# Weight supply reworked: split weight halves of the middle slots saved to DRAM in the first block and reloaded in later blocks

A Trainium2 kernel in raw Bass, reviewed for correctness before it was run.

## The reference

~~~python
import jax, jax.numpy as jnp
from jax import lax
import numpy as np
D_MODEL = 1024
BATCH = 1
SEQ = 4096
DEPTH = 1
CHUNK = 64
GLA_WIDTH = D_MODEL // 2
GLA_HEADS = 4
GLA_DV = GLA_WIDTH // GLA_HEADS
GLA_DK = GLA_DV // 2
GLA_KW = GLA_HEADS * GLA_DK
GLA_LOWRANK = 16
GLA_GATE_NORM = 16.0
HG_WIDTH = D_MODEL // 2
HG_EXPAND = 128
HG_HEADS = HG_WIDTH // HG_EXPAND
HG_DK = HG_EXPAND
HG_DV = HG_WIDTH // HG_HEADS
IN_WIDTHS = [GLA_KW, GLA_KW, GLA_WIDTH, GLA_WIDTH, GLA_LOWRANK,
             HG_WIDTH, HG_WIDTH, HG_WIDTH, HG_WIDTH, 2 * D_MODEL]
IN_TOTAL = int(sum(IN_WIDTHS))
IN_SPLITS = [int(s) for s in np.cumsum(IN_WIDTHS)[:-1]]
EPS = 1e-6
LB_FLOOR = 1e-30
kernel_name = "hybrid_gla_hgrn2_chunk_causal_adaln"
def rms_norm(x, w):
    xf = x.astype(jnp.float32)
    y = xf * lax.rsqrt(jnp.mean(xf * xf, axis=-1, keepdims=True) + EPS)
    return (y * w.astype(jnp.float32)).astype(x.dtype)
def chunk_gated_state(q, k, v, log_decay):
    B, S, H, dk = q.shape
    dv = v.shape[-1]
    N = S // CHUNK
    qc = q.reshape(B, N, CHUNK, H, dk)
    kc = k.reshape(B, N, CHUNK, H, dk).astype(jnp.float32)
    vc = v.reshape(B, N, CHUNK, H, dv).astype(jnp.float32)
    G = jnp.cumsum(log_decay.reshape(B, N, CHUNK, H, dk).astype(jnp.float32), axis=2)
    G_end = G[:, :, -1]
    k_dec = kc * jnp.exp(G_end[:, :, None] - G)
    dS = jnp.einsum('bnlhk,bnlhv->nbhkv', k_dec, vc)
    A = jnp.exp(jnp.transpose(G_end, (1, 0, 2, 3)))
    def step(S_prev, inp):
        a, d = inp
        S_new = a[..., None] * S_prev + d
        return S_new, S_new
    S0 = jnp.zeros((B, H, dk, dv), jnp.float32)
    _, S_all = lax.scan(step, S0, (A, dS))
    o = jnp.einsum('bnlhk,nbhkv->bnlhv', qc.astype(jnp.float32), S_all)
    return o.reshape(B, S, H, dv).astype(v.dtype)
def setup_inputs(seed: int = 0) -> dict:
    key = jax.random.key(seed)
    ks = jax.random.split(key, 16)
    D = D_MODEL
    nrm = jax.random.normal
    f32 = jnp.float32
    return {
        "x": nrm(ks[0], (BATCH, SEQ, D), f32),
        "c": nrm(ks[1], (BATCH, D), f32),
        "norm_w": 1.0 + 0.02 * nrm(ks[2], (DEPTH, D), f32),
        "ada_w": nrm(ks[3], (DEPTH, D, 3 * D), f32) * D ** -0.5,
        "ada_b": 0.02 * nrm(ks[4], (DEPTH, 3 * D), f32),
        "w_in": nrm(ks[5], (DEPTH, D, IN_TOTAL), f32) * D ** -0.5,
        "gla_wa2": nrm(ks[6], (DEPTH, GLA_LOWRANK, GLA_KW), f32) * GLA_LOWRANK ** -0.5,
        "gla_ba": 0.1 * nrm(ks[7], (DEPTH, GLA_KW), f32),
        "gla_norm_w": 1.0 + 0.02 * nrm(ks[8], (DEPTH, GLA_DV), f32),
        "hgrn_gamma": nrm(ks[9], (DEPTH, HG_WIDTH), f32),
        "hgrn_norm_w": 1.0 + 0.02 * nrm(ks[10], (DEPTH, HG_DV), f32),
        "merge_b": 0.02 * nrm(ks[11], (DEPTH, 2 * D), f32),
        "w_up_gla": nrm(ks[12], (DEPTH, GLA_WIDTH, D), f32) * GLA_WIDTH ** -0.5,
        "w_up_hgrn": nrm(ks[13], (DEPTH, HG_WIDTH, D), f32) * HG_WIDTH ** -0.5,
        "w_out": nrm(ks[14], (DEPTH, D, D), f32) * D ** -0.5,
        "final_norm_w": 1.0 + 0.02 * nrm(ks[15], (D,), f32),
    }
def reference(x, c, norm_w, ada_w, ada_b, w_in, gla_wa2, gla_ba, gla_norm_w, hgrn_gamma,
              hgrn_norm_w, merge_b, w_up_gla, w_up_hgrn, w_out, final_norm_w):
    B, S, _ = x.shape
    sm = jax.nn.softmax(hgrn_gamma.astype(jnp.float32), axis=0)
    lower_bounds = jnp.cumsum(sm, axis=0) - sm[0]
    c_act = jax.nn.silu(c)
    for l in range(DEPTH):
        mod = c_act @ ada_w[l] + ada_b[l]
        shift, scale, gate = jnp.split(mod, 3, axis=-1)
        h = rms_norm(x, norm_w[l]) * (1.0 + scale[:, None]) + shift[:, None]
        p = h @ w_in[l]
        gq, gk, gv, gz, glr, hq, hf, hi, hz, mg = jnp.split(p, IN_SPLITS, axis=-1)
        log_a = jax.nn.log_sigmoid((glr @ gla_wa2[l] + gla_ba[l]).astype(jnp.float32)) / GLA_GATE_NORM
        o_g = chunk_gated_state(
            (gq * GLA_DK ** -0.5).reshape(B, S, GLA_HEADS, GLA_DK),
            gk.reshape(B, S, GLA_HEADS, GLA_DK),
            gv.reshape(B, S, GLA_HEADS, GLA_DV),
            log_a.reshape(B, S, GLA_HEADS, GLA_DK))
        o_g = rms_norm(o_g, gla_norm_w[l]) * jax.nn.silu(gz.reshape(B, S, GLA_HEADS, GLA_DV))
        o_g = o_g.reshape(B, S, GLA_WIDTH)
        lb = jnp.clip(lower_bounds[l], 0.0, 1.0 - 1e-6)
        zf = hf.astype(jnp.float32)
        log_f = jnp.logaddexp(jnp.log(jnp.maximum(lb, LB_FLOOR)),
                              jnp.log1p(-lb) + jax.nn.log_sigmoid(zf))
        k_h = ((1.0 - lb) * jax.nn.sigmoid(-zf)).astype(x.dtype)
        o_h = chunk_gated_state(
            (jax.nn.silu(hq) * HG_DK ** -0.5).reshape(B, S, HG_HEADS, HG_DK),
            k_h.reshape(B, S, HG_HEADS, HG_DK),
            hi.reshape(B, S, HG_HEADS, HG_DV),
            log_f.reshape(B, S, HG_HEADS, HG_DK))
        o_h = rms_norm(o_h, hgrn_norm_w[l]) * jax.nn.silu(hz.reshape(B, S, HG_HEADS, HG_DV))
        o_h = o_h.reshape(B, S, HG_WIDTH)
        g_a, g_b = jnp.split(jax.nn.sigmoid(mg + merge_b[l]), 2, axis=-1)
        m = g_a * (o_g @ w_up_gla[l]) + g_b * (o_h @ w_up_hgrn[l])
        x = x + gate[:, None] * (m @ w_out[l])
    return rms_norm(x, final_norm_w)
_drawn_inputs = setup_inputs
def setup_inputs(seed=0):
    import zlib
    import numpy as np
    out = dict(_drawn_inputs(seed))
    spreads = {}
    factors = {'norm_w': 4.44,
     'gla_ba': 2.875,
     'gla_norm_w': 8.0,
     'hgrn_norm_w': 8.0,
     'merge_b': 8.0,
     'final_norm_w': 2.846}
    for name, (base, spread) in spreads.items():
        noise = np.random.default_rng([zlib.crc32(name.encode()), seed]).standard_normal(out[name].shape)
        drawn = base * np.exp(spread * noise) if base else spread * noise
        out[name] = __import__('jax').numpy.asarray(drawn.astype(out[name].dtype))
    for name, factor in factors.items():
        out[name] = (out[name] * factor).astype(out[name].dtype)
    return out
~~~

## The kernel before

This version passed the check below.

Parts that the change does not touch are left out, as marked.

~~~python
import concourse.bass as bass
from concourse import mybir
from contextlib import ExitStack
P = 128
D = 1024
KT = D // P
T = 512
NT = T // P
CHUNK = 64
NC_BLK = T // CHUNK
LR = 16
GKW = 256
GW = GKW + LR
HEADS = 4
EPS = 1e-6
RAW, RING = 4, 3
SLOT_W = 4 * GW
F0, GK0, I0, GV0, GQ0, HQ0, GZ0, HZ0, MG0 = 0, 4, 6, 10, 14, 16, 20, 24, 28
MG_SLOT, UP_SLOT, _s = {}, {}, MG0
for _j in range(KT):
    for _g in range(2):
        MG_SLOT[_s] = (_j, _g)
# ... lines 23 to 29 left out
SLOTS = OUT0 + 14
FEAT = [0, 4, 1, 5, 2, 6, 3, 7]
PRODUCTS = [("m", 0, 0, 0, True), ("m", 1, 0, 1, True), ("m", 1, 1, 2, True), ("s", 1, 1, 1, True),
            ("s", 0, 0, 0, False), ("s", 1, 0, 1, False), ("s", 0, 1, 0, False)]
B11, B21, T4, T1, T2, B22, T3 = 0, 2, 4, 6, 8, 10, 12
PIECES = 14
BANK_READ = {3: 2, 4: 4, 5: 8, 6: 10}
ADDS = {3: [(1, 0, 0, 0, 0), (1, 1, 1, 0, 0)],
# ... lines 38 to 40 left out
        9: [(0, 0, 0, 1, 0), (0, 1, 1, 1, 0)],
        11: [(1, 0, 0, 1, 9), (1, 1, 1, 1, 10)],
        13: [(0, 0, 2, 0, 5), (0, 0, 2, 1, 7), (0, 1, 3, 0, 6), (0, 1, 3, 1, 8)]}
ROWS_DONE = (11, 12, 14, 16)
UP_AT = {j: s for s, j in UP_SLOT.items()}
MG_AT = {v: s for s, v in MG_SLOT.items()}
STEP_AT = [GZ0 + i for i in range(8)]
OG_AT = [24, 24, 25, 26, 28, 28, 29, 29]
OT_AT = [28, 28, 28, 28, 29, 29, 30, 30]
XSQ_AT = [40, 40, 43, 44]
XR_AT = 48
X_SCALE_AT = [49, 60, 65, 65]
H_HIGH_AT = [49, 61, 65, 65]
H_LOW_AT = [50, 62, 65, 65]
assert SLOTS == 66 and SLOTS % RING == 0
RAW_AT = [s % RAW if s < 20 else (s - 20) % 3 if s < 26 else (s - 26) % RAW for s in range(SLOTS)]
RAW_NTH = [RAW_AT[:s].count(RAW_AT[s]) for s in range(SLOTS)]
RAW_NEXT = [next(n for n in range(s + 1, 2 * SLOTS) if RAW_AT[n % SLOTS] == RAW_AT[s]) for s in range(SLOTS)]
ADA_DVE = [5, 5, 6, 6, 8, 8]
ACT_LINKS, DVE_LINKS = 14, 19
def slot_width(s):
    return SLOT_W if GK0 <= s < I0 else 1024
class Signal:
    def __init__(self, sem, per, head=0):
        self.sem, self.per, self.head = sem, per, head
    def at(self, b, n):
        return b * self.per + (self.head + n)
def build(nc, x, xt, mod_in, cols, rows, w_stream, ada, out):
    fp32, f32r = mybir.dt.float32, mybir.dt.float32r
    ALU, ACT, AX = mybir.AluOpType, mybir.ActivationFunctionType, mybir.AxisListType
    NB = x.shape[0] // T
    ctx = ExitStack()
    with ctx:
        base = nc.sbuf_base
        top = [(base + 31) // 32 * 32]
        def sb(name, shape, dt, at=None):
            size = 4
            for n in shape[1:]:
                size *= n
            if at is None:
                at = top[0]
                top[0] = (at + size + 31) // 32 * 32
            return nc.alloc_sbuf_tensor_at(name, shape, dt, offset=at)
        def here():
            return top[0]
        def sem(name):
            return ctx.enter_context(nc.semaphore(name))
        def signal(name, per, head=0):
            return Signal(sem(name), per, head)
        h_at = here()
# ... lines 91 to 167 left out
        x_ss = sb("x_ss", [P, NT], fp32)
        x_rs = sb("x_rs", [P, NT], fp32)
        y_ss = sb("y_ss", [P, NT], fp32)
        y_rs = sb("y_rs", [P, NT], fp32)
        assert top[0] <= nc.sbuf_usable_end, (top[0], nc.sbuf_usable_end)
        def bank(name):
            return ctx.enter_context(nc.psum_tensor(name, [P, 512], fp32))
        A = [bank(f"A{i}") for i in range(4)]
        F = [bank(f"F{i}") for i in range(2)]
        R = [bank(f"R{i}") for i in range(2)]
        F_BANK = F + A[2:4]
        OUT_BANK = [A[0:2], A[2:4], F]
        O_BANK = {4: F[0], 5: F[1], 6: F[1], 7: R[0]}
        Y_BANK = [F[0], F[1], R[0], R[1]]
        OT_BANK = A + R + A[0:2]
        raw_in = [signal(f"raw_in{r}", RAW_AT.count(r) * 16) for r in range(RAW)]
        pieces = nc.dram_tensor("pieces", [PIECES, P, 1024], fp32, kind="Internal").ap()
        w_hi_done = signal("w_hi_done", SLOTS)
        w_split = signal("w_split", SLOTS)
        slot_done = signal("slot_done", SLOTS)
        a_done = signal("a_done", 18)
        f_copied = signal("f_copied", 4)
        gk_copied = signal("gk_copied", 4)
        i_copied = signal("i_copied", 4)
        gv_copied = signal("gv_copied", 4)
        z_sig = signal("z_sig", 8)
        z_used = signal("z_used", 8)
        gq_used = signal("gq_used", 2)
        hq_sig = signal("hq_sig", 4)
        hq_used = signal("hq_used", 4)
        mg_used = signal("mg_used", 16, 16)
        up_used = signal("up_used", 8)
        m_hi_done = signal("m_hi_done", 8)
        m_split = signal("m_split", 8)
# ... lines 202 to 249 left out
            sem("c_ready"), sem("mod_ready"))
        gla_open = sem("gla_open")
        act_pre, dve_pre, pool_pow = sem("act_pre"), sem("dve_pre"), sem("pool_pow")
        def wait_tile(eng, b, group, t, s):
            if t < 3:
                eng.wait_ge(a_done.sem, a_done.at(b, 3 * group + t + 1))
            else:
                eng.wait_ge(slot_done.sem, slot_done.at(b, s + 1))
        def pair(j, first):
            return gates[:, j - 2, :, :] if first and j >= 2 else xf[:, j % 2, :, :]
        def xy(t):
            return xy_[t // 2][:, t % 2, :]
        block = ctx.enter_context(nc.Block())
        @block.sync
        def _(sp):
            def load_w(s):
                r = RAW_AT[s]
                src = pieces[s - OUT0, :, :] if s >= OUT0 else w_stream[s, :, 0:slot_width(s)]
                sp.dma_start(w_raw[:, r, 0:slot_width(s)], src).then_inc(raw_in[r].sem, 16)
            def load_x(nb, t):
                sp.dma_start(xn[:, t % 2, :],
                             x[bass.ds(nb * T + t * P, P), :]).then_inc(xn_in[t % 2].sem, 16)
            def load_first_x(t):
                sp.dma_start(x_first[:, t, :], x[t * P:(t + 1) * P, :]).then_inc(first_x_in[t], 16)
            def load_pair(nb, j, first=False):
                sp.dma_start(pair(j, first), xt[bass.ds(nb * P, P), j * 2 * T:(j + 1) * 2 * T]
                             .rearrange("p (k n) -> p k n", k=2)).then_inc(
                                 first_xf_in[j] if first else xf_in[j % 2].sem, 16)
            def load_ada(n):
                for half in range(2):
                    ks = slice(4 * half, 4 * half + 4)
                    sp.dma_start(ada_w[n][:, ks, :], ada[n, :, half * 2048:(half + 1) * 2048]
                                 .rearrange("p (k n) -> p k n", k=4)).then_inc(ada_in[n][half], 16)
            def load_row(dst, at, signals=const_in):
                sp.dma_start(dst, rows[0:1, at:at + dst.shape[1]].partition_broadcast(P)
                             .rearrange("p a n -> p (a n)")).then_inc(signals, 16)
            sp.sem_inc(out_stored.sem, 64)
            sp.dma_start(col[:, :], cols[:, :]).then_inc(col_in, 16)
            load_ada(0)
            load_row(row_bc[:, 0, :], 0, gamma_in)
# ... lines 290 to 300 left out
            load_w(3)
            sp.wait_ge(x_sq.sem, x_sq.at(0, 4))
            load_ada(4)
            load_row(gate_bc[:, :], 1792 + 2 * D, gate_b_in)
            load_row(ba_bc, 512)
            load_row(fnw_bc[:, :], 768)
            for t in range(NT):
                sp.dma_start(wa2[32 * t:32 * t + LR, :], mod_in[:, :]).then_inc(const_in, 16)
            def store_out(b, since):
                for t in range(NT):
                    sp.wait_ge(y_ready.sem, y_ready.at(b, since + t + 1))
                    sp.dma_start(out[bass.ds(b * T + (since + t) * P, P), :], xy(t)).then_inc(out_stored.sem, 16)
            def body(b, last, first=False):
                for s in range(SLOTS):
                    if first and s == 0:
                        sp.wait_ge(ada_pe, 4)
                        sp.wait_ge(modT, 4)
                        load_ada(5)
                    if not (last and RAW_NEXT[s] >= SLOTS):
                        sp.wait_ge(w_split.sem, w_split.at(b, s + 1))
                        if RAW_NEXT[s] == OUT0:
                            sp.wait_ge(pieces_out, PIECES * 16)
                        load_w(RAW_NEXT[s] % SLOTS)
                    if s in (37, 38) and not last:
                        load_x(b + 1, s - 37)
                    if s == 43 and not last:
                        for t in (2, 3):
                            sp.wait_ge(x_sq.sem, x_sq.at(b + 1, t - 1))
                            load_x(b + 1, t)
                    if s in (50, 51) and not last:
                        sp.wait_ge(x_sq.sem, x_sq.at(b + 1, s - 47))
                        load_pair(b + 1, s - 50)
                    if s in (54, 65) and not last:
                        n = 1 if s == 54 else 2
                        sp.wait_ge(h_split.sem, h_split.at(b + 1, n))
                        load_pair(b + 1, n + 1)
                    if s in (54, 56):
                        if s == 54:
                            sp.wait_ge(up_used.sem, up_used.at(b, 8))
                        for t in (0, 1) if s == 54 else (2, 3):
                            if s == 56:
                                sp.wait_ge(s_lo_done.sem, s_lo_done.at(b, t - 1))
                            sp.dma_start(xy(t), x[bass.ds(b * T + t * P, P), :]).then_inc(xy_in[t // 2].sem, 16)
                    if s == 3 and not first:
                        store_out(b, -NT)
                if last:
                    store_out(b, 0)
            for b in range(NB):
                body(b, b == NB - 1, first=(b == 0))
            sp.wait_ge(out_stored.sem, out_stored.at(NB, 0))
        @block.gpsimd
        def _(pool):
            links = [0]
            def link(ins):
                links[0] += 1
                ins.then_inc(pool_link, 1)
                pool.wait_ge(pool_link, links[0])
            link(nc.gpsimd.memset(ident[:, :], 0.0))
            link(nc.gpsimd.affine_select(out=ident[:, :], in_=ident[:, :], compare_op=ALU.not_equal, fill=1.0,
# ... lines 360 to 376 left out
            pw = [0]
            def inverse_root(dst, src, ready):
                k = dst.shape[1]
                nc.gpsimd.tensor_tensor(dst, src, eps_t[:, 0:k], ALU.add).then_inc(pool_pow, 1)
                pw[0] += 1
                pool.wait_ge(pool_pow, pow_base(pw[0]))
                nc.gpsimd.tensor_tensor(dst, dst, mhalf[:, 0:k], ALU.pow).then_inc(ready.sem, 1)
            pow_base = lambda n: n
            def x_tile(nb, t):
                pool.wait_ge(x_sq.sem, x_sq.at(nb, t + 1))
                inverse_root(x_rs[:, t:t + 1], x_ss[:, t:t + 1], x_rstd)
            for t in range(NT):
                x_tile(0, t)
            head = pw[0]
            PER = 8 + 2 * NT
            def out_pieces():
                G = nc.gpsimd.tensor_tensor
# ... lines 394 to 398 left out
                def store(i, piece):
                    stored[0] += 1
                    pool.dma_start(pieces[piece, :, :], w_b[:, i, :]).then_inc(pieces_out, 16)
                def gated(i, q):
                    pool.wait_ge(b_in[i], 16 * (q + 1))
# ... lines 404 to 406 left out
                for q in range(2):
                    if q == 0:
                        pool.wait_ge(ada_pe, 5)
                    else:
                        pool.wait_ge(pieces_out, 16 * stored[0])
                    for i, part in ((0, 0), (2, 2), (3, 6), (1, 4)):
                        pool.dma_start(w_b[:, i, :], w_stream[OUT0 + part + q, :, 0:1024]).then_inc(b_in[i], 16)
                    if q == 0:
                        pool.wait_ge(mg_used.sem, 16)
# ... lines 416 to 418 left out
                    gated(1, q)
                    pool.wait_ge(pieces_out, 16 * stored[0])
                    done(G(w_b[:, 0, :], w_b[:, 1, :], w_b[:, 0, :], ALU.subtract))
                    store(0, T1 + q)
# ... lines 423 to 429 left out
            def m_sums(b, jp):
                G = nc.gpsimd.tensor_tensor
# ... lines 432 to 435 left out
                pool.wait_ge(m_link.sem, m_link.at(b, 3 * jp + 1))
                G(a[:, late], a[:, early], a[:, late], ALU.subtract).then_inc(m_link.sem, 1)
                pool.wait_ge(m_link.sem, m_link.at(b, 3 * jp + 2))
                G(a[:, early], c[:, late], a[:, early], ALU.subtract).then_inc(m_link.sem, 1)
                pool.wait_ge(m_link.sem, m_link.at(b, 3 * jp + 3))
                G(c[:, early], c[:, early], a[:, early], ALU.subtract).then_inc(s_sum.sem, 1)
            def body(b, last, first=False):
                nonlocal pow_base
# ... lines 444 to 457 left out
                for t in range(NT):
                    pool.wait_ge(y_sq.sem, y_sq.at(b, t + 1))
                    inverse_root(y_rs[:, t:t + 1], y_ss[:, t:t + 1], y_rstd)
            for b in range(NB):
                body(b, b == NB - 1, first=(b == 0))
        @block.scalar
        def _(act):
            AF = nc.scalar.activation
            link_at = [None, 0, 0]
            def link(ins):
                link_at[1] += 1
                ins.then_inc(act_link, 1)
                act.wait_ge(act_link, link_at[0] * ACT_LINKS + (link_at[2] + link_at[1])
                            if link_at[0] is not None else link_at[1])
            def split_hi(b, s):
                r = RAW_AT[s]
                act.wait_ge(raw_in[r].sem, raw_in[r].at(b, (RAW_NTH[s] + 1) * 16))
                n = slot_width(s)
                AF(w_hi[:, s % RING, 0:n], w_raw[:, r, 0:n], ACT.Copy).then_inc(w_hi_done.sem, 1)
            def x_square(nb, t, first=False):
                if first:
                    act.wait_ge(first_x_in[t], 16)
                else:
                    act.wait_ge(xn_in[t % 2].sem, xn_in[t % 2].at(nb, (t // 2 + 1) * 16))
                if t:
                    act.wait_ge(x_sq.sem, x_sq.at(nb, t))
                link(AF(h_tmp[:, :, :].rearrange("p a n -> p (a n)"), x_first[:, t, :] if first else xn[:, t % 2, :],
                        ACT.Square, scale=D ** -0.5, accum_out=x_ss[:, t:t + 1]))
                nc.scalar.activation(small[:, 0:1], x_ss[:, t:t + 1], ACT.Copy).then_inc(x_sq.sem, 1)
            def h_high(nb, j, first=False):
                act.wait_ge(x_scaled.sem, x_scaled.at(nb, j + 1))
                for kk in range(2):
                    k = 2 * j + kk
                    last = AF(h_hi[:, k, :], pair(j, first)[:, kk, :], ACT.Identity, bias=s_col[:, k:k + 1])
# ... lines 492 to 496 left out
            for n in range(4):
# ... lines 498 to 504 left out
                act.wait_ge(ada_pe, n + 1)
                AF(mod_row[:, n * 512:(n + 1) * 512], A[n][:, :], ACT.Copy).then_inc(mod_copied, 1)
            split_hi(0, 0)
            act.wait_ge(mod_ready, 1)
# ... lines 509 to 519 left out
            def y_square(b, t):
                act.wait_ge(y_add.sem, y_add.at(b, ROWS_DONE[t]))
                link(AF(h_tmp[:, :, :].rearrange("p a n -> p (a n)"), xy(t), ACT.Square, scale=D ** -0.5,
                        accum_out=y_ss[:, t:t + 1]))
                nc.scalar.activation(small[:, 1:2], y_ss[:, t:t + 1], ACT.Copy).then_inc(y_sq.sem, 1)
            def s_high(b, jp):
                if jp < 3:
# ... lines 527 to 530 left out
                AF(s_hi[:, two, :].rearrange("p k n -> p (k n)"), m_raw[:, two, :].rearrange("p k n -> p (k n)"),
                   ACT.Copy).then_inc(s_hi_done.sem, 1)
            def body(b, last):
                link_at[0], link_at[1] = b, 0
                for s in range(SLOTS):
                    if s == F0 + 3:
                        for t in range(NT):
                            wait_tile(act, b, 0, t, s)
                            AF(z_f[:, t, :], F_BANK[t][:, :], ACT.Copy).then_inc(f_copied.sem, 1)
                    if s == GK0 + 1:
                        for t in range(NT):
                            wait_tile(act, b, 1, t, s)
                            AF(lr[:, t, 0:LR], A[t][:, GKW:GW], ACT.Copy)
                            AF(gk[:, t, :], A[t][:, 0:GKW], ACT.Copy).then_inc(gk_copied.sem, 1)
                    if s == I0 + 3:
                        for t in range(NT):
                            wait_tile(act, b, 2, t, s)
                            AF(v_h[:, t, :], A[t][:, :], ACT.Copy).then_inc(i_copied.sem, 1)
                    if s == GV0 + 3:
                        for t in range(NT):
                            wait_tile(act, b, 3, t, s)
                            AF(v_g[:, t, :], A[t][:, :], ACT.Copy).then_inc(gv_copied.sem, 1)
                    for fam, at in ((0, GZ0 + 3), (1, HZ0 + 3)):
                        if s == at:
                            if fam:
                                act.wait_ge(og_ready.sem, og_ready.at(b, 4))
                            for t in range(NT):
# ... lines 558 to 560 left out
                                AF(v_g[:, t, :], A[t][:, :], ACT.Sigmoid).then_inc(z_sig.sem, 1)
                    act.wait_ge(slot_done.sem, slot_done.at(b, s + 1))
                    if GQ0 <= s < HQ0:
                        n = s - GQ0
                        AF(q_g[:, n, :], F[n % 2][:, :], ACT.Copy, scale=0.125).then_inc(gq_used.sem, 1)
                    if HQ0 <= s < GZ0:
                        n = s - HQ0
                        if n >= 2:
                            act.wait_ge(hq_used.sem, hq_used.at(b, n - 1))
                        AF(gates[:, 0, n % 2, :], F[n % 2][:, :], ACT.Sigmoid).then_inc(hq_sig.sem, 1)
                    if s in MG_SLOT:
                        j, g = MG_SLOT[s]
                        if j >= 2 and g == 0:
                            act.wait_ge(m_split.sem, m_split.at(b, j - 1))
                        AF(gates[:, j % 2, g, :], F[g][:, :], ACT.Sigmoid,
                           bias=merge_b[:, g * KT + FEAT[j]:g * KT + FEAT[j] + 1]).then_inc(mg_used.sem, 1)
                    if not (last and s + RING >= SLOTS):
                        split_hi(b if s + RING < SLOTS else b + 1, (s + RING) % SLOTS)
                    if s in UP_SLOT:
                        j = UP_SLOT[s]
                        act.wait_ge(up_used.sem, up_used.at(b, j + 1))
                        AF(m_hi[:, j, :], m_raw[:, j, :], ACT.Copy).then_inc(m_hi_done.sem, 1)
                    for jp, at in ((0, OUT0 - 1), (1, OUT0 - 1), (2, OUT0), (3, OUT0 + 1)):
                        if s == at:
                            s_high(b, jp)
                    if s == OUT0 + 12:
                        for t in (0, 1):
                            y_square(b, t)
                    if s == 4:
                        act.wait_ge(f_copied.sem, f_copied.at(b, 4))
                        link(AF(flat(t1), flat(z_f), ACT.Abs))
                    if s == 5:
                        link(AF(flat(t1), flat(t1), ACT.Exp, scale=-1.0))
# ... lines 594 to 600 left out
                    if s == 7:
                        act.wait_ge(lrT_done.sem, lrT_done.at(b, 1))
                        act.wait_ge(out_stored.sem, out_stored.at(b, 0))
                        AF(lrT[:, :], R[0][:, 0:P], ACT.Copy).then_inc(lrT_copied.sem, 1)
                    if s == 12:
                        act.wait_ge(log_f_ready.sem, log_f_ready.at(b, 1))
                        AF(flat(lf_hi), flat(z_f), ACT.Copy).then_inc(lf_hi_done.sem, 1)
                    if s == 13:
                        act.wait_ge(log_a_ready.sem, log_a_ready.at(b, 1))
                        AF(flat(la_hi), flat(y_g), ACT.Copy).then_inc(la_hi_done.sem, 1)
                    if s == 11:
                        act.wait_ge(y_added.sem, y_added.at(b, 1))
# ... lines 613 to 637 left out
                    for i in range(8):
                        if s == STEP_AT[i] + 1:
                            fam, t = divmod(i, 4)
                            if i == 0:
                                act.wait_ge(out_stored.sem, out_stored.at(b, 0))
                                act.wait_ge(pieces_out, PIECES * 16)
                            act.wait_ge(o_done.sem, o_done.at(b, i + 1))
                            if fam == 0:
# ... lines 646 to 650 left out
                            else:
                                AF(o_tm[:, t, 512:1024], O_BANK[i][:, :], ACT.Copy).then_inc(o_copied.sem, 1)
                            act.wait_ge(o_copied.sem, o_copied.at(b, i + 1))
                            if i:
# ... lines 655 to 676 left out
                        for t in (2, 3):
                            y_square(b, t)
                assert last or link_at[1] == ACT_LINKS, f"ACT_LINKS {link_at[1]}"
            for b in range(NB):
                body(b, b == NB - 1)
        @block.vector
        def _(dve):
            V = nc.vector
            link_at = [None, 0, 0]
            def link(ins):
                link_at[1] += 1
                ins.then_inc(dve_link, 1)
                dve.wait_ge(dve_link, link_at[0] * DVE_LINKS + (link_at[2] + link_at[1])
                            if link_at[0] is not None else link_at[1])
            def split_lo(b, s):
                dve.wait_ge(w_hi_done.sem, w_hi_done.at(b, s + 1))
                n = slot_width(s)
                V.tensor_tensor(w_lo[:, s % RING, 0:n], w_raw[:, RAW_AT[s], 0:n],
                                w_hi[:, s % RING, 0:n].bitcast(fp32), ALU.subtract).then_inc(w_split.sem, 1)
            def root_diagonals(nb):
                dve.wait_ge(x_rstd.sem, x_rstd.at(nb, NT))
                for t in range(NT):
                    last = V.tensor_scalar(h_tmp[:, t, :], ident[:, :], x_rs[:, t:t + 1], None, ALU.mult)
                last.then_inc(x_diag.sem, 1)
            def x_scale(nb, j, first=False):
                tiles = pair(j, first)
                dve.wait_ge(first_xf_in[j] if first else xf_in[j % 2].sem,
                            16 if first else xf_in[j % 2].at(nb, (j // 2 + 1) * 16))
                if j == 0:
                    dve.wait_ge(xr_done.sem, xr_done.at(nb, 1))
                for kk in range(2):
                    k = 2 * j + kk
                    last = V.scalar_tensor_tensor(out=tiles[:, kk, :], in0=tiles[:, kk, :],
                                                  scalar=a_col[:, k:k + 1], in1=R[0][:, :],
# ... lines 711 to 745 left out
            dve.wait_ge(gamma_in, 16)
            V.tensor_tensor(c2, c1, c1, ALU.subtract).then_inc(dve_pre, 1)
            ada_partial(1)
            dve.wait_ge(act_pre, 2)
# ... lines 750 to 807 left out
            def body(b, last, first=False):
                link_at[0], link_at[1] = b, 0
                for s in range(SLOTS):
                    if s in (GZ0 + 3, HZ0 + 3):
                        fam = (s - GZ0) // 4
                        for t in range(NT):
                            dve.wait_ge(z_sig.sem, z_sig.at(b, 4 * fam + t + 1))
                            V.tensor_tensor(v_g[:, t, :], A[t][:, :], v_g[:, t, :],
                                            ALU.mult).then_inc(z_used.sem, 1)
                    dve.wait_ge(slot_done.sem, slot_done.at(b, s + 1))
                    if HQ0 <= s < GZ0:
                        n = s - HQ0
                        dve.wait_ge(hq_sig.sem, hq_sig.at(b, n + 1))
                        V.scalar_tensor_tensor(out=q_h[:, n, :], in0=F[n % 2][:, :], scalar=float(P) ** -0.5,
                                               in1=gates[:, 0, n % 2, :], op0=ALU.mult,
                                               op1=ALU.mult).then_inc(hq_used.sem, 1)
                    if s in UP_SLOT:
                        j = UP_SLOT[s]
                        dve.wait_ge(mg_used.sem, mg_used.at(b, 2 * j + 2))
                        for g in range(2):
                            ins = V.tensor_tensor(gates[:, j % 2, g, :], gates[:, j % 2, g, :],
                                                  A[2 * (j % 2) + g][:, :], ALU.mult)
                            if g:
                                link(ins)
                        V.tensor_tensor(m_raw[:, j, :], gates[:, j % 2, 0, :], gates[:, j % 2, 1, :],
                                        ALU.add).then_inc(up_used.sem, 1)
                    if s == SLOTS - 1:
                        bank_adds(b, s - OUT0)
                    if not (last and s + RING >= SLOTS):
                        split_lo(b if s + RING < SLOTS else b + 1, (s + RING) % SLOTS)
                    if first and s in (1, 3):
                        gate_partial(s // 2)
                    if first and s in (5, 7):
                        gate_column(s // 7)
                    if s in UP_SLOT:
                        dve.wait_ge(m_hi_done.sem, m_hi_done.at(b, j + 1))
                        V.tensor_tensor(m_lo[:, j, :], m_raw[:, j, :], m_hi[:, j, :].bitcast(fp32),
                                        ALU.subtract).then_inc(m_split.sem, 1)
                    if s == OUT0 - 1:
                        dve.wait_ge(m_split.sem, m_split.at(b, 8))
                        early, late = slice(0, T // 2), slice(T // 2, T)
                        one_, two_ = m_raw[:, 6, :], m_raw[:, 7, :]
                        for n, (to, x0, x1, op) in enumerate((
                                (two_[:, late], one_[:, late], two_[:, late], ALU.add),
                                (one_[:, late], one_[:, early], one_[:, late], ALU.subtract),
                                (one_[:, early], two_[:, late], one_[:, early], ALU.subtract))):
                            V.tensor_tensor(to, x0, x1, op).then_inc(sum_link.sem, 1)
                            dve.wait_ge(sum_link.sem, sum_link.at(b, n + 1))
                        V.tensor_tensor(two_[:, early], two_[:, early], one_[:, early],
                                        ALU.subtract).then_inc(last_sum.sem, 1)
                    for jp, at in ((0, OUT0), (1, OUT0), (2, OUT0 + 1), (3, OUT0 + 2)):
                        if s == at:
                            two = slice(2 * jp, 2 * jp + 2)
                            dve.wait_ge(s_hi_done.sem, s_hi_done.at(b, jp + 1))
                            V.tensor_tensor(s_lo[:, two, :], m_raw[:, two, :], s_hi[:, two, :].bitcast(fp32),
                                            ALU.subtract).then_inc(s_lo_done.sem, 1)
                    if s - OUT0 in ADDS and s < SLOTS - 1:
                        bank_adds(b, s - OUT0)
# ... lines 866 to 873 left out
                    if s == 8:
                        V.tensor_tensor(t1[:, :, :], z_f[:, :, :], over_tiles(c1, 512),
                                        ALU.subtract).then_inc(f_dve.sem, 1)
                        link(V.tensor_tensor(z_f[:, :, :], z_f[:, :, :], over_tiles(c1, 512), ALU.max))
                    if s == 11:
# ... lines 879 to 881 left out
                    if s == 12:
                        dve.wait_ge(lf_hi_done.sem, lf_hi_done.at(b, 1))
                        V.tensor_tensor(lf_lo[:, :, :], z_f[:, :, :], lf_hi[:, :, :].bitcast(fp32),
                                        ALU.subtract).then_inc(lf_split.sem, 1)
                    if s == 13:
                        dve.wait_ge(la_hi_done.sem, la_hi_done.at(b, 1))
                        V.tensor_tensor(la_lo[:, :, :], y_g[:, :, :], la_hi[:, :, :].bitcast(fp32),
                                        ALU.subtract).then_inc(la_split.sem, 1)
                    if s == 9:
                        dve.wait_ge(y_done.sem, y_done.at(b, 1))
# ... lines 892 to 894 left out
                    if s == 12:
                        dve.wait_ge(g_act.sem, g_act.at(b, 1))
                        V.scalar_tensor_tensor(out=y_g[:, :, :], in0=y_g[:, :, :], scalar=0.0, in1=t3[:, :, :],
                                               op0=ALU.min, op1=ALU.subtract).then_inc(log_a_ready.sem, 1)
                    if s in (14, 15):
                        for t in (0, 1) if s == 14 else (2, 3):
                            dve.wait_ge(grev_h_done.sem, grev_h_done.at(b, t + 1))
                            dve.wait_ge(a_h_exp.sem, a_h_exp.at(b, t + 1))
                            V.scalar_tensor_tensor(out=pk[:, t, :], in0=R[t % 2][:, :], scalar=keep[:, 0:1],
                                                   in1=pk[:, t, :], op0=ALU.mult,
                                                   op1=ALU.subtract).then_inc(grev_h_used.sem, 1)
                    if s == 17:
                        dve.wait_ge(kexp_g.sem, kexp_g.at(b, 2))
# ... lines 908 to 959 left out
                    for i in range(8):
                        if s == OT_AT[i]:
# ... lines 962 to 964 left out
                            V.scalar_tensor_tensor(
# ... lines 966 to 968 left out
                                in1=o_hi[:, 4 * fam:4 * fam + 4, frames].bitcast(fp32),
                                op0=ALU.mult, op1=ALU.subtract).then_inc(o_split.sem, 1)
                    if not last:
                        if s == XR_AT - 1:
# ... lines 973 to 989 left out
        def _(pe):
            mm, tr = nc.tensor.matmul, nc.tensor.transpose
            ADA_BANK = A + F
# ... lines 993 to 1024 left out
            PASSES = ((0, 0), (0, 1), (1, 0))
            h_, w_, o_, m_, s_ = (h_hi, h_lo), (w_hi, w_lo), (o_hi, o_lo), (m_hi, m_lo), (s_hi, s_lo)
            def token_major(b, s, part, parts, k_per, width, src, free, free_n=(1, 2, 3, 4), banks=A):
                if s < GK0:
                    pe.wait_ge(h_split.sem, h_split.at(b, s + 1))
                for t in range(NT):
# ... lines 1031 to 1041 left out
                    if t == NT - 1:
                        last.then_inc(slot_done.sem, 1)
                    elif part == parts - 1:
                        last.then_inc(a_done.sem, 1)
            def feature_major(b, s, dst):
                for k in range(KT):
                    for n, (iw, ia) in enumerate(PASSES):
                        last = mm(dst[:, :], w_[iw][:, s % RING, k * P:(k + 1) * P], h_[ia][:, k, :],
                                  start=(k == 0 and n == 0), stop=(k == KT - 1 and n == 2))
                last.then_inc(slot_done.sem, 1)
            def slot(b, s):
                if s == 19:
                    pe.wait_ge(a_h_in.sem, a_h_in.at(b, 64))
                    pe.wait_ge(a_g_in.sem, a_g_in.at(b, 64))
                    pe.wait_ge(kexp_g.sem, kexp_g.at(b, 2))
                pe.wait_ge(w_split.sem, w_split.at(b, s + 1))
                if s < GK0:
                    token_major(b, s, s - F0, 4, 2, 512, h_, y_add, (-11, -10, -5, -4), F_BANK)
                elif s < I0:
                    token_major(b, s, s - GK0, 2, 4, GW, h_, f_copied, (0, 0, 3, 4))
                elif s < GV0:
                    token_major(b, s, s - I0, 4, 2, 512, h_, gk_copied)
                elif s < GQ0:
                    token_major(b, s, s - GV0, 4, 2, 512, h_, i_copied)
                elif s < HQ0:
                    n = s - GQ0
                    if n == 0:
                        pe.wait_ge(y_added.sem, y_added.at(b, 1))
                    feature_major(b, s, F[n])
                elif s < GZ0:
                    n = s - HQ0
# ... lines 1073 to 1088 left out
                elif s in UP_SLOT:
# ... lines 1090 to 1094 left out
                    for g in range(2):
                        for k in range(HEADS):
                            for n, (iw, ia) in enumerate(PASSES):
                                kk = 4 * g + k
                                last = mm(A[2 * (j % 2) + g][:, :], w_[iw][:, s % RING, kk * P:(kk + 1) * P],
                                          o_[ia][:, kk, :], start=(k == 0 and n == 0),
                                          stop=(k == HEADS - 1 and n == 2))
                    last.then_inc(slot_done.sem, 1)
                else:
                    n, q = divmod(s - OUT0, 2)
# ... lines 1105 to 1116 left out
                    for tt in range(2):
                        at = half * (T // 2) + tt * P
                        for kk in range(2):
                            for n_, (ia, iw) in enumerate(PASSES):
                                last = mm(OUT_BANK[pair_][tt][:, :], src[ia][:, 2 * (2 * q + kk) + f, at:at + P],
                                          w_[iw][:, s % RING, kk * 512:(kk + 1) * 512],
                                          start=(fresh and q == 0 and kk == 0 and n_ == 0),
                                          stop=(q == 1 and kk == 1 and n_ == 2), skip_group_check=True)
                    last.then_inc(slot_done.sem, 1)
            def increments(b, i):
                fam, t = divmod(i, 4)
# ... lines 1128 to 1279 left out
def kernel(**inputs):
# ... lines 1281 to 1286 left out
    for name, a in layout(np, inp).items():
        a = np.ascontiguousarray(a)
        arrays[f"in_{name}"] = a
        aps[name] = nc.dram_tensor(f"in_{name}", a.shape, mybir.dt.from_np(a.dtype), kind="ExternalInput").ap()
    out = nc.dram_tensor("result", list(aps["x"].shape), mybir.dt.float32, kind="ExternalOutput").ap()
# ... lines 1292 to 1295 left out
~~~

## The change

Every block of 512 rows used to reload all 66 raw weight slots and split each into a rounded high half and a low remainder on ScalarE and VectorE. The change does that splitting for slots 3 to 51 only in block 0, stores both halves in an internal DRAM tensor, and in blocks 1 to 7 loads them by DMA straight into the `w_hi`/`w_lo` ring. Slots 0 to 2 and the output slots 52 to 65 still come from raw weights and are numbered by one running list, `USES`. The sync engine's other transfers are moved to suit its new pace.

~~~diff
--- before.py
+++ after.py
@@ -52,11 +52,17 @@
 X_SCALE_AT = [49, 60, 65, 65]
 H_HIGH_AT = [49, 61, 65, 65]
 H_LOW_AT = [50, 62, 65, 65]
 assert SLOTS == 66 and SLOTS % RING == 0
-RAW_AT = [s % RAW if s < 20 else (s - 20) % 3 if s < 26 else (s - 26) % RAW for s in range(SLOTS)]
-RAW_NTH = [RAW_AT[:s].count(RAW_AT[s]) for s in range(SLOTS)]
-RAW_NEXT = [next(n for n in range(s + 1, 2 * SLOTS) if RAW_AT[n % SLOTS] == RAW_AT[s]) for s in range(SLOTS)]
+BLOCKS = 8
+KEPT = range(RING, OUT0)
+def from_raw(b, s):
+    return b == 0 or s not in KEPT
+USES = [(b, s) for b in range(BLOCKS) for s in range(SLOTS) if from_raw(b, s)]
+USE = {v: u for u, v in enumerate(USES)}
+def kept_nth(b, s):
+    per = len([n for n in KEPT if n % RING == s % RING])
+    return (b - 1) * per + (s - RING) // RING
 ADA_DVE = [5, 5, 6, 6, 8, 8]
 ACT_LINKS, DVE_LINKS = 14, 19
 def slot_width(s):
     return SLOT_W if GK0 <= s < I0 else 1024
@@ -68,8 +74,9 @@
 def build(nc, x, xt, mod_in, cols, rows, w_stream, ada, out):
     fp32, f32r = mybir.dt.float32, mybir.dt.float32r
     ALU, ACT, AX = mybir.AluOpType, mybir.ActivationFunctionType, mybir.AxisListType
     NB = x.shape[0] // T
+    assert NB == BLOCKS
     ctx = ExitStack()
     with ctx:
         base = nc.sbuf_base
         top = [(base + 31) // 32 * 32]
@@ -179,12 +186,14 @@
         OUT_BANK = [A[0:2], A[2:4], F]
         O_BANK = {4: F[0], 5: F[1], 6: F[1], 7: R[0]}
         Y_BANK = [F[0], F[1], R[0], R[1]]
         OT_BANK = A + R + A[0:2]
-        raw_in = [signal(f"raw_in{r}", RAW_AT.count(r) * 16) for r in range(RAW)]
+        raw_in = [sem(f"raw_in{r}") for r in range(RAW)]
+        halves_in = [sem(f"halves_in{r}") for r in range(RING)]
+        halves_kept = [sem(f"halves_kept{r}") for r in range(RING)]
+        halves = nc.dram_tensor("halves", [len(KEPT), 2, P, SLOT_W], fp32, kind="Internal").ap()
         pieces = nc.dram_tensor("pieces", [PIECES, P, 1024], fp32, kind="Internal").ap()
-        w_hi_done = signal("w_hi_done", SLOTS)
-        w_split = signal("w_split", SLOTS)
+        w_hi_done, w_split = sem("w_hi_done"), sem("w_split")
         slot_done = signal("slot_done", SLOTS)
         a_done = signal("a_done", 18)
         f_copied = signal("f_copied", 4)
         gk_copied = signal("gk_copied", 4)
@@ -261,12 +270,22 @@
             return xy_[t // 2][:, t % 2, :]
         block = ctx.enter_context(nc.Block())
         @block.sync
         def _(sp):
-            def load_w(s):
-                r = RAW_AT[s]
+            def load_w(u):
+                s, r = USES[u][1], u % RAW
                 src = pieces[s - OUT0, :, :] if s >= OUT0 else w_stream[s, :, 0:slot_width(s)]
-                sp.dma_start(w_raw[:, r, 0:slot_width(s)], src).then_inc(raw_in[r].sem, 16)
+                sp.dma_start(w_raw[:, r, 0:slot_width(s)], src).then_inc(raw_in[r], 16)
+            def keep_halves(s):
+                n = slot_width(s)
+                for i, part in ((0, w_hi), (1, w_lo)):
+                    sp.dma_start(halves[s - RING, i, :, 0:n],
+                                 part[:, s % RING, 0:n].bitcast(fp32)).then_inc(halves_kept[s % RING], 16)
+            def load_halves(s):
+                n = slot_width(s)
+                for i, part in ((0, w_hi), (1, w_lo)):
+                    sp.dma_start(part[:, s % RING, 0:n].bitcast(fp32),
+                                 halves[s - RING, i, :, 0:n]).then_inc(halves_in[s % RING], 16)
             def load_x(nb, t):
                 sp.dma_start(xn[:, t % 2, :],
                              x[bass.ds(nb * T + t * P, P), :]).then_inc(xn_in[t % 2].sem, 16)
             def load_first_x(t):
@@ -315,22 +334,33 @@
                     if first and s == 0:
                         sp.wait_ge(ada_pe, 4)
                         sp.wait_ge(modT, 4)
                         load_ada(5)
-                    if not (last and RAW_NEXT[s] >= SLOTS):
-                        sp.wait_ge(w_split.sem, w_split.at(b, s + 1))
-                        if RAW_NEXT[s] == OUT0:
-                            sp.wait_ge(pieces_out, PIECES * 16)
-                        load_w(RAW_NEXT[s] % SLOTS)
-                    if s in (37, 38) and not last:
-                        load_x(b + 1, s - 37)
-                    if s == 43 and not last:
+                    if from_raw(b, s):
+                        u = USE[b, s]
+                        sp.wait_ge(w_split, u + 1)
+                        if first and s in KEPT:
+                            keep_halves(s)
+                        if u + RAW < len(USES):
+                            if USES[u + RAW] == (0, OUT0):
+                                sp.wait_ge(pieces_out, PIECES * 16)
+                            load_w(u + RAW)
+                    if not first and s + RING in KEPT:
+                        if (b, s) == (1, 0):
+                            for r in range(RING):
+                                sp.wait_ge(halves_kept[r], 32 * len([n for n in KEPT if n % RING == r]))
+                        sp.wait_ge(slot_done.sem, slot_done.at(b, s + 1))
+                        load_halves(s + RING)
+                    early = 0 if first else 3
+                    if s + early in (37, 38) and not last:
+                        load_x(b + 1, s + early - 37)
+                    if s + early == 43 and not last:
                         for t in (2, 3):
                             sp.wait_ge(x_sq.sem, x_sq.at(b + 1, t - 1))
                             load_x(b + 1, t)
-                    if s in (50, 51) and not last:
-                        sp.wait_ge(x_sq.sem, x_sq.at(b + 1, s - 47))
-                        load_pair(b + 1, s - 50)
+                    if s + early in (50, 51) and not last:
+                        sp.wait_ge(x_sq.sem, x_sq.at(b + 1, s + early - 47))
+                        load_pair(b + 1, s + early - 50)
                     if s in (54, 65) and not last:
                         n = 1 if s == 54 else 2
                         sp.wait_ge(h_split.sem, h_split.at(b + 1, n))
                         load_pair(b + 1, n + 1)
@@ -340,9 +370,9 @@
                         for t in (0, 1) if s == 54 else (2, 3):
                             if s == 56:
                                 sp.wait_ge(s_lo_done.sem, s_lo_done.at(b, t - 1))
                             sp.dma_start(xy(t), x[bass.ds(b * T + t * P, P), :]).then_inc(xy_in[t // 2].sem, 16)
-                    if s == 3 and not first:
+                    if s == 2 and not first:
                         store_out(b, -NT)
                 if last:
                     store_out(b, 0)
             for b in range(NB):
@@ -469,12 +499,15 @@
                 ins.then_inc(act_link, 1)
                 act.wait_ge(act_link, link_at[0] * ACT_LINKS + (link_at[2] + link_at[1])
                             if link_at[0] is not None else link_at[1])
             def split_hi(b, s):
-                r = RAW_AT[s]
-                act.wait_ge(raw_in[r].sem, raw_in[r].at(b, (RAW_NTH[s] + 1) * 16))
+                u = USE[b, s]
+                r = u % RAW
+                act.wait_ge(raw_in[r], 16 * (u // RAW + 1))
+                if b == 0 and s - RING in KEPT:
+                    act.wait_ge(halves_kept[s % RING], 32 * (s // RING - 1))
                 n = slot_width(s)
-                AF(w_hi[:, s % RING, 0:n], w_raw[:, r, 0:n], ACT.Copy).then_inc(w_hi_done.sem, 1)
+                AF(w_hi[:, s % RING, 0:n], w_raw[:, r, 0:n], ACT.Copy).then_inc(w_hi_done, 1)
             def x_square(nb, t, first=False):
                 if first:
                     act.wait_ge(first_x_in[t], 16)
                 else:
@@ -573,10 +606,11 @@
                         if j >= 2 and g == 0:
                             act.wait_ge(m_split.sem, m_split.at(b, j - 1))
                         AF(gates[:, j % 2, g, :], F[g][:, :], ACT.Sigmoid,
                            bias=merge_b[:, g * KT + FEAT[j]:g * KT + FEAT[j] + 1]).then_inc(mg_used.sem, 1)
-                    if not (last and s + RING >= SLOTS):
-                        split_hi(b if s + RING < SLOTS else b + 1, (s + RING) % SLOTS)
+                    to = (b, s + RING) if s + RING < SLOTS else (b + 1, s + RING - SLOTS)
+                    if to in USE:
+                        split_hi(*to)
                     if s in UP_SLOT:
                         j = UP_SLOT[s]
                         act.wait_ge(up_used.sem, up_used.at(b, j + 1))
                         AF(m_hi[:, j, :], m_raw[:, j, :], ACT.Copy).then_inc(m_hi_done.sem, 1)
@@ -688,12 +722,13 @@
                 ins.then_inc(dve_link, 1)
                 dve.wait_ge(dve_link, link_at[0] * DVE_LINKS + (link_at[2] + link_at[1])
                             if link_at[0] is not None else link_at[1])
             def split_lo(b, s):
-                dve.wait_ge(w_hi_done.sem, w_hi_done.at(b, s + 1))
+                u = USE[b, s]
+                dve.wait_ge(w_hi_done, u + 1)
                 n = slot_width(s)
-                V.tensor_tensor(w_lo[:, s % RING, 0:n], w_raw[:, RAW_AT[s], 0:n],
-                                w_hi[:, s % RING, 0:n].bitcast(fp32), ALU.subtract).then_inc(w_split.sem, 1)
+                V.tensor_tensor(w_lo[:, s % RING, 0:n], w_raw[:, u % RAW, 0:n],
+                                w_hi[:, s % RING, 0:n].bitcast(fp32), ALU.subtract).then_inc(w_split, 1)
             def root_diagonals(nb):
                 dve.wait_ge(x_rstd.sem, x_rstd.at(nb, NT))
                 for t in range(NT):
                     last = V.tensor_scalar(h_tmp[:, t, :], ident[:, :], x_rs[:, t:t + 1], None, ALU.mult)
@@ -832,10 +867,11 @@
                         V.tensor_tensor(m_raw[:, j, :], gates[:, j % 2, 0, :], gates[:, j % 2, 1, :],
                                         ALU.add).then_inc(up_used.sem, 1)
                     if s == SLOTS - 1:
                         bank_adds(b, s - OUT0)
-                    if not (last and s + RING >= SLOTS):
-                        split_lo(b if s + RING < SLOTS else b + 1, (s + RING) % SLOTS)
+                    to = (b, s + RING) if s + RING < SLOTS else (b + 1, s + RING - SLOTS)
+                    if to in USE:
+                        split_lo(*to)
                     if first and s in (1, 3):
                         gate_partial(s // 2)
                     if first and s in (5, 7):
                         gate_column(s // 7)
@@ -1053,9 +1089,12 @@
                 if s == 19:
                     pe.wait_ge(a_h_in.sem, a_h_in.at(b, 64))
                     pe.wait_ge(a_g_in.sem, a_g_in.at(b, 64))
                     pe.wait_ge(kexp_g.sem, kexp_g.at(b, 2))
-                pe.wait_ge(w_split.sem, w_split.at(b, s + 1))
+                if from_raw(b, s):
+                    pe.wait_ge(w_split, USE[b, s] + 1)
+                else:
+                    pe.wait_ge(halves_in[s % RING], 32 * (kept_nth(b, s) + 1))
                 if s < GK0:
                     token_major(b, s, s - F0, 4, 2, 512, h_, y_add, (-11, -10, -5, -4), F_BANK)
                 elif s < I0:
                     token_major(b, s, s - GK0, 2, 4, GW, h_, f_copied, (0, 0, 3, 4))
~~~

## The check

The check is the build for the chip, then a run in the instruction-level simulator with its race detector on. The run must end, and the outputs must be finite and agree with the reference within bounds. The ways it can end:

A. it passes
B. a data race: two accesses to the same memory (SBUF, PSUM or DRAM) that nothing orders, a PSUM bank conflict among them
C. a semaphore race: a wait that different increments can meet, or an increment or clear that is not ordered with a wait and can change what the wait sees
D. deadlock or hang: instructions wait on each other for ever, whether the build finds the cycle, the simulator stops, or the run times out
E. NaN or inf turns up in an output or on the way
F. wrong values: finite, but they differ from the reference by more than the check allows
G. a read of memory that was never written or still holds another tile's data, or an access out of bounds
H. the build refuses the kernel: no space, an operand or instruction that the hardware rules do not allow, or a check of the builder such as low-precision accumulation
I. the chip stops the program with an error

## The review, before the run

Geometry: `OUT0` is 52, so `KEPT` is slots 3 to 51, 49 slots: 17 for ring slot 0 and 16 each for slots 1 and 2. `USES` has 66 + 7·17 = 185 entries.

**Raw ring.** `load_w(u + RAW)` follows `wait_ge(w_split, u + 1)`, so both readers of `w_raw[u % 4]` are finished: ScalarE through `w_hi_done`, VectorE directly. `split_hi` waits `16 * (u // RAW + 1)`, with one load in flight per raw slot. Uses 62 to 65 load (1,0), (1,1), (1,2), (1,52); (1,62) is use 79 and loads use 83 = (2,0). ScalarE and VectorE visit `to in USE` in list order, so the plain counts of `w_hi_done` and `w_split` match. The last block's (8, x) is not in `USE`. The `pieces_out` wait sits at u = 48, where it was before, and later piece loads follow in program order.

**Saving in block 0.** `keep_halves(s)` runs after `w_split`, so both halves are written. The ring slot's next writer waits `32 * (s // RING - 1)`. For s = 6 that is 32, for s = 54 it is 17·32, exactly the DMAs issued by then. `split_lo` inherits this through `w_hi_done`. Slots 55 onward have no save to wait for. `keep_halves` precedes the `x_sq` waits at s = 43, 50 and 51, so those cannot starve ScalarE.

**Reloading.** `load_halves(s + RING)` waits `slot_done.at(b, s + 1)`, after the last matmul that reads that ring slot. TensorE waits `32 * (kept_nth + 1)`, and `(s - 3) // 3` is the position within the ring slot. Both DMAs are needed to reach that value, and the next pair is issued only after the slot is consumed. At (1, 0) the sync engine waits for all stores (17·32, 16·32, 16·32) before any DRAM read. Slots 52 to 54 are split after `slot_done` of 49 to 51, which follows `halves_in`.

**Format.** Both DMA sides are fp32 through `bitcast`, so HWDGE casts nothing and the rounded bits survive. Widths use `slot_width(s)` both ways, so no unwritten column is read. Numerics do not change. A back-end objection to float32r operands last written by an fp32 DMA remains a small build risk.

**Hang.** `store_out` at s = 2 blocks on `y_ready` with halves loaded through slot 5. In the old code it blocked with raw slots loaded through 7, and VectorE's iteration 5 needed slot 8 for its split. The y rows must therefore be ready by about iteration 5, which needs only slots up to 5. ScalarE's first `out_stored` wait is at s = 7. At s = 40 the `x_sq` waits come after slot 43 is loaded, and ScalarE produces them at its iteration 40. At s = 47 and 48 they need iterations 43 and 44.

**Shifted x loads.** `load_x` at s = 34 follows `slot_done` of 34. TensorE has waited `h_split` for all four pairs by slot 3, so the old contents of `xf` are consumed. `load_pair` keeps its `x_sq` waits.

**Least trusted place.** `pe.wait_ge(w_split...)` also ordered TensorE after VectorE and ScalarE work three slots back, and `w_hi_done` ordered VectorE after ScalarE. In blocks 1 to 7 both are gone for slots 3 to 51.

One real dependence on VectorE's earlier work is visible. GK's banks A0 and A1 wait `y_add.at(b, 0)`, and the previous block's final `bank_adds` read them. That call stands before `split_lo` of the next block's slot 2, and slot 2 is still raw, so TensorE still waits for it.

The other visible reuses have their own signals: `gk_copied`, `i_copied`, `y_added`, `hq_used`, `m_split`, `mg_used`, `up_used`. `gates` at MG j = 0 is covered by `og_ready`. Some bank waits and buffer aliases lie in omitted lines, so a leftover race cannot be fully excluded.

Six more semaphores and counts up to 3808 look affordable.

Chances: A 72%, B 12%, C 2%, D 4%, E 1%, F 2%, G 1%, H 5%, I 1%.

Forecast: A

## The result

The version passed the check. It also gave the right result on a Trainium2 chip.

## An earlier try

An earlier version of this change failed with a semaphore race:

~~~text
SemaphoreRace: Activation (I-2769) waits for semaphore $107 halves_kept >= 32, which can be met by SP (I-170) (incremented it to 16), SP (I-171) (incremented it to 32) and also by SP (I-174) (incremented it to 48), SP (I-175) (incremented it to 64): on hardware the wait may pass after either.
~~~

From that version to this one:

~~~diff
--- before.py
+++ after.py
@@ -183,19 +183,19 @@
         F = [bank(f"F{i}") for i in range(2)]
         R = [bank(f"R{i}") for i in range(2)]
         F_BANK = F + A[2:4]
         OUT_BANK = [A[0:2], A[2:4], F]
         O_BANK = {4: F[0], 5: F[1], 6: F[1], 7: R[0]}
         Y_BANK = [F[0], F[1], R[0], R[1]]
         OT_BANK = A + R + A[0:2]
         raw_in = [sem(f"raw_in{r}") for r in range(RAW)]
         halves_in = [sem(f"halves_in{r}") for r in range(RING)]
-        halves_kept = sem("halves_kept")
+        halves_kept = [sem(f"halves_kept{r}") for r in range(RING)]
         halves = nc.dram_tensor("halves", [len(KEPT), 2, P, SLOT_W], fp32, kind="Internal").ap()
         pieces = nc.dram_tensor("pieces", [PIECES, P, 1024], fp32, kind="Internal").ap()
         w_hi_done, w_split = sem("w_hi_done"), sem("w_split")
         slot_done = signal("slot_done", SLOTS)
         a_done = signal("a_done", 18)
         f_copied = signal("f_copied", 4)
         gk_copied = signal("gk_copied", 4)
         i_copied = signal("i_copied", 4)
         gv_copied = signal("gv_copied", 4)
@@ -273,19 +273,19 @@
         def _(sp):
             def load_w(u):
                 s, r = USES[u][1], u % RAW
                 src = pieces[s - OUT0, :, :] if s >= OUT0 else w_stream[s, :, 0:slot_width(s)]
                 sp.dma_start(w_raw[:, r, 0:slot_width(s)], src).then_inc(raw_in[r], 16)
             def keep_halves(s):
                 n = slot_width(s)
                 for i, part in ((0, w_hi), (1, w_lo)):
                     sp.dma_start(halves[s - RING, i, :, 0:n],
-                                 part[:, s % RING, 0:n].bitcast(fp32)).then_inc(halves_kept, 16)
+                                 part[:, s % RING, 0:n].bitcast(fp32)).then_inc(halves_kept[s % RING], 16)
             def load_halves(s):
                 n = slot_width(s)
                 for i, part in ((0, w_hi), (1, w_lo)):
                     sp.dma_start(part[:, s % RING, 0:n].bitcast(fp32),
                                  halves[s - RING, i, :, 0:n]).then_inc(halves_in[s % RING], 16)
             def load_x(nb, t):
                 sp.dma_start(xn[:, t % 2, :],
                              x[bass.ds(nb * T + t * P, P), :]).then_inc(xn_in[t % 2].sem, 16)
             def load_first_x(t):
@@ -340,19 +340,20 @@
                         sp.wait_ge(w_split, u + 1)
                         if first and s in KEPT:
                             keep_halves(s)
                         if u + RAW < len(USES):
                             if USES[u + RAW] == (0, OUT0):
                                 sp.wait_ge(pieces_out, PIECES * 16)
                             load_w(u + RAW)
                     if not first and s + RING in KEPT:
                         if (b, s) == (1, 0):
-                            sp.wait_ge(halves_kept, len(KEPT) * 32)
+                            for r in range(RING):
+                                sp.wait_ge(halves_kept[r], 32 * len([n for n in KEPT if n % RING == r]))
                         sp.wait_ge(slot_done.sem, slot_done.at(b, s + 1))
                         load_halves(s + RING)
                     early = 0 if first else 3
                     if s + early in (37, 38) and not last:
                         load_x(b + 1, s + early - 37)
                     if s + early == 43 and not last:
                         for t in (2, 3):
                             sp.wait_ge(x_sq.sem, x_sq.at(b + 1, t - 1))
                             load_x(b + 1, t)
@@ -497,19 +498,19 @@
                 link_at[1] += 1
                 ins.then_inc(act_link, 1)
                 act.wait_ge(act_link, link_at[0] * ACT_LINKS + (link_at[2] + link_at[1])
                             if link_at[0] is not None else link_at[1])
             def split_hi(b, s):
                 u = USE[b, s]
                 r = u % RAW
                 act.wait_ge(raw_in[r], 16 * (u // RAW + 1))
                 if b == 0 and s - RING in KEPT:
-                    act.wait_ge(halves_kept, 32 * (s - 2 * RING + 1))
+                    act.wait_ge(halves_kept[s % RING], 32 * (s // RING - 1))
                 n = slot_width(s)
                 AF(w_hi[:, s % RING, 0:n], w_raw[:, r, 0:n], ACT.Copy).then_inc(w_hi_done, 1)
             def x_square(nb, t, first=False):
                 if first:
                     act.wait_ge(first_x_in[t], 16)
                 else:
                     act.wait_ge(xn_in[t % 2].sem, xn_in[t % 2].at(nb, (t // 2 + 1) * 16))
                 if t:
                     act.wait_ge(x_sq.sem, x_sq.at(nb, t))
~~~

## Why

The earlier try decides the main point. It had the same plan, and in the part of the diff shown it differed only in `halves_kept`, which was one semaphore for all saves.

In that version the wait was `32 * (s - 2 * RING + 1)`, which equals 32 only for s = 6. Counting the increments in order, 16 and 32 come from the two saves of slot 3, and 48 and 64 from the two saves of slot 4. `keep_halves(4)` needs only slot 4's split, and ScalarE does that split two trips before slot 6's. So both pairs of DMAs could be in flight when ScalarE waited for 32. Slot 4's completions could fill the count while slot 3's halves were still being read. ScalarE could then overwrite ring slot 0 under the store, and DRAM would hold mixed weights for seven blocks. That damage is inferred and not run; the tool stopped at the ambiguous wait.

**Why the repaired count is sound.** `halves_kept[s % RING]` now receives only saves of its own ring slot. Before slot 6 is split, ring slot 0 has issued only slot 3's two saves. `keep_halves(6)` waits for `w_split` of slot 6, and that follows the very wait in question. So `32 * (s // RING - 1)` equals everything that can have been issued on that semaphore before the wait passes: 32 at s = 6, 512 at s = 52 and 53, 544 at s = 54. A wait equal to the whole issued total has only one set of increments that can meet it.

**DRAM write before read.** At `(b, s) == (1, 0)` the sync engine waits for 544, 512 and 512, which are all the saves. The splits of slots 52 to 54 already wait for the same totals in block 0, so this is a second guard. A run without it is not shown.

**Reload.** `load_halves(s + RING)` follows `slot_done.at(b, s + 1)`, so the last matmul on that ring slot is finished. TensorE waits `32 * (kept_nth(b, s) + 1)` on a semaphore per ring slot. The next pair on it cannot start until TensorE has passed that wait and used the data. A single `halves_in` for all three ring slots would recreate the ambiguity; not run.

**Raw loads.** `load_w(u + RAW)` waits `w_split` at `u + 1`, so each raw slot has at most one load in flight, and `16 * (u // RAW + 1)` counts it exactly. `USES` has 66 + 7·17 = 185 entries, and the sync engine, ScalarE, VectorE and TensorE walk it in order.

**Order that `w_split` no longer supplies.** For slots 3 to 51 of later blocks TensorE no longer follows VectorE through `w_split`. Slots 0 to 2 stay raw, and VectorE issues slot 2's split after `bank_adds(b, s - OUT0)` of the last slot. TensorE therefore still follows those adds before GK starts. Extending `KEPT` down to slot 0 would remove that link, though the `h_split` waits of slots 2 and 3 look like a second one, since `H_LOW_AT` puts the last two pairs at VectorE's trip 65, where `bank_adds` comes first; not run.

**The shifted x loads.** In the old code `w_split` of slot 37 came from VectorE's trip 34, after `slot_done` of slot 34. With `early = 3` the load stands at s = 34 and waits that same `slot_done`. The transfer keeps nearly the same place behind TensorE.

The evidence does not settle whether the shift by 3 or the move of `store_out` to s = 2 is needed, since no run shown leaves either out. Bank waits and buffer aliases in omitted lines rest here on the passing run and the chip result, not on reading.

## On a chip

A simulator pass does not by itself show what happens on a chip. The Trainium skill's page "DMA: Bandwidth & Descriptors" reports stale data on trn2 when two DMAs in flight shared a semaphore. Here the code keeps the counts of `raw_in`, `halves_in` and `halves_kept` unambiguous, and the result above says the version was also right on a Trainium2 chip; how many runs that covers is not shown.

## The review in hindsight

The forecast was right. The deciding step was the count on the save side: "For s = 6 that is 32, for s = 54 it is 17·32, exactly the DMAs issued by then." A wait that equals everything that can be issued on its semaphore before it passes cannot be met by a different set of increments, which is what the earlier try lacked.

The second good step was following the order that `w_split` used to give TensorE. It found that slot 2's raw split still places the final `bank_adds` before GK.

One real gap is emphasis. The count was given without its reason, namely that `keep_halves` of the next slot in the same ring position sits behind the wait. It also did not say why three semaphores are needed where one would look sufficient. The earlier failure was exactly there, so the reason was worth writing out, though the count itself and the 2% for C were right for this version.

The hang argument for `store_out` ("must therefore be ready by about iteration 5") was drawn from the old schedule surviving, not from the producers of `y_ready`. It held, but more loosely than the counts.

## What to carry to other kernels

When several DMAs can be in flight on one semaphore, check that each wait has only one set of increments that can meet it, as a wait equal to the total that can have been issued on it before the wait passes has, not just that the number matches program order. Give each ring position its own semaphore, and confirm that the next DMA on it is issued only behind the wait. The Trainium skill's page "DMA: Bandwidth & Descriptors" gives the reason: the engines of a transfer finish independently, so a later DMA's completions can fill an earlier one's count.
